# A change to a kernel

A Trainium2 kernel in Tile. Each change is traced through the code before it is run; then its result is given, and at the end why.

## The inputs

From the reference program:

~~~python
D_MODEL = 1024
BATCH = 1
SEQ = 1024
DEPTH = 1
EPS = 1e-5
D_SSD = D_MODEL
SSD_HEAD_DIM = 64
SSD_HEADS = D_SSD // SSD_HEAD_DIM
SSD_GROUPS = 2
SSD_HEADS_PER_GROUP = SSD_HEADS // SSD_GROUPS
SSD_STATE = 128
CONV_WIDTH = 4
CHUNK = 128
D_XBC = D_SSD + 2 * SSD_GROUPS * SSD_STATE
D_ATTN = D_MODEL
ATTN_HEADS = 8
ATTN_QK_DIM = 64
ATTN_V_DIM = D_ATTN // ATTN_HEADS
D_QK = ATTN_HEADS * 2 * ATTN_QK_DIM
Q_BLOCK = 128
D_MIX = D_SSD + D_ATTN
SPLITS = [D_SSD,
          D_SSD + D_XBC,
          D_SSD + D_XBC + SSD_HEADS,
          D_SSD + D_XBC + SSD_HEADS + D_QK,
          D_SSD + D_XBC + SSD_HEADS + 2 * D_QK,
          D_SSD + D_XBC + SSD_HEADS + 2 * D_QK + D_ATTN]
D_IN_PROJ = SPLITS[-1] + D_ATTN
kernel_name = 'hybrid_ssd_diffattn_block'
_drawn_inputs = setup_inputs
def setup_inputs(seed: int = 0) -> dict:
    key = jax.random.key(seed)
    ks = jax.random.split(key, 18)
    f32 = jnp.float32
    x = jax.random.normal(ks[0], (BATCH, SEQ, D_MODEL), f32)
    norm_gain = 1.0 + 0.02 * jax.random.normal(ks[1], (DEPTH, D_MODEL), f32)
    w_in = jax.random.normal(ks[2], (DEPTH, D_MODEL, D_IN_PROJ), f32) * D_MODEL ** -0.5
    conv_w = jax.random.normal(ks[3], (DEPTH, CONV_WIDTH, D_XBC), f32) * CONV_WIDTH ** -0.5
    conv_b = 0.02 * jax.random.normal(ks[4], (DEPTH, D_XBC), f32)
    u = jax.random.uniform(ks[5], (DEPTH, SSD_HEADS), f32)
    dt0 = jnp.exp(u * (math.log(0.1) - math.log(0.001)) + math.log(0.001))
    dt_bias = dt0 + jnp.log(-jnp.expm1(-dt0))
    a_log = jnp.log(jax.random.uniform(ks[6], (DEPTH, SSD_HEADS), f32, 1.0, 16.0))
    d_skip = 1.0 + 0.1 * jax.random.normal(ks[7], (DEPTH, SSD_HEADS), f32)
    ssd_norm_gain = 1.0 + 0.02 * jax.random.normal(ks[8], (DEPTH, D_SSD), f32)
    lambda_q1 = 0.1 * jax.random.normal(ks[9], (DEPTH, ATTN_QK_DIM), f32)
    lambda_k1 = 0.1 * jax.random.normal(ks[10], (DEPTH, ATTN_QK_DIM), f32)
    lambda_q2 = 0.1 * jax.random.normal(ks[11], (DEPTH, ATTN_QK_DIM), f32)
    lambda_k2 = 0.1 * jax.random.normal(ks[12], (DEPTH, ATTN_QK_DIM), f32)
    subln_gain = 1.0 + 0.02 * jax.random.normal(ks[13], (DEPTH, ATTN_V_DIM), f32)
    w_out = jax.random.normal(ks[14], (DEPTH, D_MIX, D_MODEL), f32) * D_MIX ** -0.5
    final_norm_gain = 1.0 + 0.02 * jax.random.normal(ks[15], (D_MODEL,), f32)
    return {'x': x, 'norm_gain': norm_gain, 'w_in': w_in, 'conv_w': conv_w,
            'conv_b': conv_b, 'dt_bias': dt_bias, 'a_log': a_log, 'd_skip': d_skip,
            'ssd_norm_gain': ssd_norm_gain, 'lambda_q1': lambda_q1,
            'lambda_k1': lambda_k1, 'lambda_q2': lambda_q2, 'lambda_k2': lambda_k2,
            'subln_gain': subln_gain, 'w_out': w_out, 'final_norm_gain': final_norm_gain}
def setup_inputs(seed=0):
    import zlib
    import numpy as np
    out = dict(_drawn_inputs(seed))
    spreads = {}
    factors = {'conv_b': 3.783,
     'ssd_norm_gain': 21.381,
     'lambda_q1': 35.295,
     'lambda_k1': 51.372,
     'lambda_k2': 29.048,
     'subln_gain': 39.536,
     'final_norm_gain': 8.181,
     'lambda_q2': 8.0}
    for name, (base, spread) in spreads.items():
        noise = np.random.default_rng([zlib.crc32(name.encode()), seed]).standard_normal(out[name].shape)
        drawn = base * np.exp(spread * noise) if base else spread * noise
        out[name] = __import__('jax').numpy.asarray(drawn.astype(out[name].dtype))
    for name, factor in factors.items():
        out[name] = (out[name] * factor).astype(out[name].dtype)
    return out
~~~

## The kernel

This version passes the check below. Parts that the changes do not touch are left out, as marked.

~~~python
from contextlib import ExitStack
import concourse.bass as bass
import concourse.tile as tile
from concourse import mybir
from concourse._compat import with_exitstack
from concourse.masks import make_identity
F32 = mybir.dt.float32
F32R = mybir.dt.float32r
BF16 = mybir.dt.bfloat16
AF = mybir.ActivationFunctionType
ALU = mybir.AluOpType
AX = mybir.AxisListType
P = 128
S = 1024
D = 1024
NT = S // P
ND = D // P
HALF = 512
EPS = 1e-5
HEADS = 8
DT_COLS = slice(2560, 2576)
B_Z, B_XBC, B_Q, B_K, B_V, B_ZA = 0, 8, 20, 28, 36, 44
N_ROWS = 77
MASKED = -1.0e30
LAMBDA_INIT = 0.8 - 0.6
LN_1024 = 6.931471805599453
SQ_MAX = 3.4028234663852886e38 * 2.0**-24
O_MAX = 1.9e19
# ... lines 29 to 39 left out
):
    nc = tc.nc
    V, A, G, T = nc.vector, nc.scalar, nc.gpsimd, nc.tensor
    dma = nc.sync.dma_start
    const = ctx.enter_context(tc.tile_pool(name="const", bufs=1))
    big = ctx.enter_context(tc.tile_pool(name="big", bufs=1))
    sm = ctx.enter_context(tc.tile_pool(name="sm", bufs=4))
    psum = ctx.enter_context(tc.tile_pool(name="psum", bufs=1, space=bass.MemoryType.PSUM))
    dram = ctx.enter_context(tc.tile_pool(name="dram", bufs=1, space=bass.MemoryType.DRAM))
    def big_tile(tag, bufs, shape, dt=F32, name=None):
        return big.tile(shape, dt, tag=tag, bufs=bufs, name=name or tag)
    def tA(shape, dt=F32, name="tA"):
        return big_tile("A", 4, shape, dt, name)
    def tB(shape, dt=F32, name="tB"):
        return big_tile("B", 3, shape, dt, name)
    def tG(shape, dt=F32, name="tG"):
        return big_tile("G", 13, shape, dt, name)
    def tH(shape, dt=F32, name="tH"):
        return big_tile("H", 5, shape, dt, name)
    def tK(shape, dt=F32, name="tK"):
        return big_tile("K", 4, shape, dt, name)
    def tRaw(name="raw"):
        return big_tile("raw", 2, [P, ND, P], F32, name)
    def ps_mm():
        return psum.tile([P, HALF], F32, tag="mm", bufs=2, name="mm")
    ps_pool = [None]
    def ps_s():
        return ps_pool[0].tile([P, S], F32, tag="S", bufs=2, name="S")
    def ps_1():
        return ps_pool[0].tile([P, HALF], F32, tag="S1", bufs=4, name="S1")
    def ps_t():
        return psum.tile([P, HALF], F32, tag="tp", bufs=1, name="tp")
    def ps_o():
        return psum.tile([P, HALF], F32, tag="o", bufs=1, name="o")
    def bcast(ap, n):
        return bass.AP(ap.tensor, ap.offset, [[0, P], [1, n]])
    xf = x.flatten_outer_dims()
    of = out.flatten_outer_dims()
    w_out2 = w_out.flatten_outer_dims()
    tt_d = {
        (k0, k1): [dram.tile([k1 - k0, P, HALF], F32, name=f"tt_d{k0}_{n}") for n in range(2)]
        for k0, k1 in ((0, 4), (4, 8), (8, 12), (12, 15), (15, 16))
    }
    def tt_of(k, t):
        (k0, _), tiles = next((ks, v) for ks, v in tt_d.items() if ks[0] <= k < ks[1])
        return tiles[t // 4], k - k0
    acs_d = dram.tile([P, P], F32, name="acs_d")
    def load_raw(blocks, name):
        raws = []
        for n, b in enumerate(blocks):
            raw = tRaw(f"raw_{name}{n}")
            dma(raw, w_blocks[b])
            raws.append(raw)
        return raws
    ident = const.tile([P, P], F32, name="ident")
# ... lines 95 to 104 left out
    raw_bc0 = [tA([P, ND, P], name=f"raw_bc0{n}") for n in range(2)]
    for n, raw in enumerate(raw_bc0):
# ... lines 107 to 109 left out
    vecs = const.tile([P, 3, 16], F32, name="vecs")
    dma(vecs, bass.AP(vectors.tensor, vectors.offset, [[0, P], [16, 3], [1, 16]]))
    lams = tK([P, 6, 64], name="lams")
    dma(lams[:, 0:4, :], bass.AP(vectors.tensor, vectors.offset + 48, [[0, P], [64, 4], [1, 64]]))
    half_pow = const.tile([P, 8], F32, name="half_pow")
    V.memset(half_pow, -0.5)
    junk = const.tile([P, P], BF16, name="junk")
    pp = ps_o()
    T.transpose(pp[:, :P], prow, ident)
    cwb = const.tile([P, 60], F32, name="cwb")
    ng = const.tile([P, 8], F32, name="ng")
    A.activation(ng, pp[:, 60:68], AF.Copy)
    A.activation(cwb, pp[:, 0:60], AF.Copy, scale=0.5)
    sg = const.tile([P, 8], F32, name="sg")
    A.activation(sg, pp[:, 68:76], AF.Copy, scale=0.5)
    g8 = const.tile([P, 1], F32, name="g8")
    A.activation(g8, pp[:, 76:77], AF.Copy, scale=0.5 * (1.0 - LAMBDA_INIT))
    ps_pool[0] = tc.tile_pool(name="psum_ssd", bufs=1, space=bass.MemoryType.PSUM)
    phase = ExitStack()
    ps_pool[0] = phase.enter_context(ps_pool[0])
    uh = [big_tile("u", 4, [P, ND, HALF], F32R, f"uh{n}") for n in range(2)]
    ul = [big_tile("u", 4, [P, ND, HALF], F32R, f"ul{n}") for n in range(2)]
    def rsqrt_mean(ss, n, scale, name):
        m = sm.tile([P, n], F32, tag=f"ms{n}", name=f"m_{name}")
        G.tensor_scalar(m, ss, scale, EPS, ALU.mult, ALU.add)
        r = sm.tile([P, n], F32, tag=f"rs{n}", name=f"r_{name}")
        G.tensor_tensor(r, m, half_pow[:, :n], ALU.pow)
        return r
    for half in range(2):
        for t in range(4 * half, 4 * half + 4):
            ss = sm.tile([P, 1], F32, tag="ss1", name=f"ssx{t}")
            A.activation(tH([P, D], BF16, "sqx"), x_t[t], AF.Square, accum_out=ss)
            r = rsqrt_mean(ss, 1, 1.0 / D, f"x{t}")
            V.tensor_scalar(x_t[t], x_t[t], r, None, ALU.mult)
        for d in range(ND):
            pt = ps_t() if d == 4 else ps_o() if d == 5 else ps_1()
            for t in range(4):
                T.transpose(pt[:, t * P : (t + 1) * P], x_t[4 * half + t][:, d * P : (d + 1) * P], ident)
            A.activation(uh[half][:, d, :], pt, AF.Copy, scale=ng[:, d : d + 1])
            V.scalar_tensor_tensor(
                ul[half][:, d, :], pt, ng[:, d : d + 1], uh[half][:, d, :].bitcast(F32), op0=ALU.mult, op1=ALU.subtract
            )
    def load_w(b0, b1, name, raws=None):
        hi = big_tile("whi", 2, [P, ND, 2 * P], F32R, f"hi_{name}")
        lo = big_tile("wlo", 2, [P, ND, 2 * P], F32R, f"lo_{name}")
        for n, raw in enumerate(raws or load_raw((b0, b1), name)):
            cut = slice(n * P, (n + 1) * P)
            A.activation(hi[:, :, cut], raw, AF.Copy)
            V.tensor_tensor(lo[:, :, cut], raw, hi[:, :, cut].bitcast(F32), ALU.subtract)
        return hi, lo
    def proj_ch(w, n, half, ps):
        hi, lo = w
        cut = slice(n * P, (n + 1) * P)
        for d in range(ND):
            T.matmul(ps, hi[:, d, cut], uh[half][:, d, :], start=(d == 0), stop=False)
            T.matmul(ps, hi[:, d, cut], ul[half][:, d, :], start=False, stop=False)
            T.matmul(ps, lo[:, d, cut], uh[half][:, d, :], start=False, stop=(d == ND - 1))
    def proj_tok(w, t, ps):
        hi, lo = w
        half, cut = t // 4, slice((t % 4) * P, (t % 4 + 1) * P)
        for d in range(ND):
            T.matmul(ps, uh[half][:, d, cut], hi[:, d, :], start=(d == 0), stop=False)
            T.matmul(ps, uh[half][:, d, cut], lo[:, d, :], start=False, stop=False)
            T.matmul(ps, ul[half][:, d, cut], hi[:, d, :], start=False, stop=(d == ND - 1))
    tri = const.tile([P, P], F32, name="tri")
    G.memset(tri, 1.0)
# ... lines 176 to 178 left out
    nega = const.tile([P, 16], F32, name="nega")
    A.activation(nega, vecs[:, 1, :], AF.Exp)
    V.tensor_scalar(nega, nega, -1.0, None, ALU.mult)
    def const_tile(name):
        return const.tile([P, NT, 16], F32, name=name)
    def heads_bc(ap):
        return ap.unsqueeze(1).to_broadcast([P, NT, 16])
    dts, acs, ea, dec, cd = (const_tile(n) for n in ("dts", "acs", "ea", "dec", "cd"))
    def flat(ap):
        return ap.rearrange("p t h -> p (t h)")
    dtmp = tH([P, 4, NT, 16], name="dtmp")
    dtv, dta, dtb, dtc = (dtmp[:, n] for n in range(4))
    def find_dt():
        V.scalar_tensor_tensor(dta, dtv, -1.0, dtv, op0=ALU.mult, op1=ALU.min)
        A.activation(dta, dta, AF.Exp)
        V.tensor_scalar(dtb, dta, 2.0, None, ALU.add)
        V.reciprocal(dtb, dtb)
        V.tensor_tensor(dta, dta, dtb, ALU.mult)
        V.tensor_tensor(dtb, dta, dta, ALU.mult)
        V.tensor_scalar(dtc, dtb, 1.0 / 17.0, None, ALU.mult)
        for k in range(7, 0, -1):
            V.scalar_tensor_tensor(dtc, dtc, 1.0 / (2 * k + 1), dtb, op0=ALU.add, op1=ALU.mult)
        V.scalar_tensor_tensor(dtc, dtc, 1.0, dta, op0=ALU.add, op1=ALU.mult)
        V.tensor_scalar(dtv, dtv, 0.0, None, ALU.max)
        V.scalar_tensor_tensor(dts, dtc, 2.0, dtv, op0=ALU.mult, op1=ALU.add)
        V.tensor_tensor(dta, dts, heads_bc(nega), ALU.mult)
        ones = tK([P, P], name="ones")
        V.memset(ones, 1.0)
        pac = ps_1()
        T.matmul(pac[:, 0:P], tri, dta.rearrange("p t h -> p (t h)"), start=True, stop=True)
        T.matmul(pac[:, P : 2 * P], ones, dta.rearrange("p t h -> p (t h)"), start=True, stop=True)
        V.tensor_copy(flat(acs), pac[:, 0:P])
        V.tensor_tensor(flat(dec), pac[:, P : 2 * P], flat(acs), ALU.subtract)
        A.activation(flat(dec), flat(dec), AF.Exp)
        V.tensor_tensor(dec, dec, dts, ALU.mult)
        A.activation(flat(ea), flat(acs), AF.Exp)
        A.activation(flat(cd), pac[:, P : 2 * P], AF.Exp)
        pat = ps_1()
        T.transpose(pat[:, :P], flat(acs), ident)
        acsT = tH([P, P], name="acsT")
        V.tensor_copy(acsT, pat[:, :P])
        dma(acs_d, acsT)
    def conv_proj(w, n, j, half, raw, acc):
        ps = ps_mm()
        proj_ch(w, n, half, ps)
        cut = slice(half * HALF, (half + 1) * HALF)
        A.activation(raw[:, cut], ps, AF.Copy)
        A.activation(acc[:, cut], ps, AF.Identity, bias=cwb[:, 48 + j : 49 + j], scale=cwb[:, 36 + j : 37 + j])
    def conv_taps(j, raw, acc):
        for k in range(1, 4):
            c = 12 * (3 - k) + j
            V.scalar_tensor_tensor(
                acc[:, k:S], raw[:, 0 : S - k], cwb[:, c : c + 1], acc[:, k:S], op0=ALU.mult, op1=ALU.add
            )
        res = tG([P, S], name=f"cv{j}")
        A.activation(raw, acc, AF.Tanh)
        V.scalar_tensor_tensor(res, raw, 1.0, acc, op0=ALU.add, op1=ALU.mult)
        return res
    def conv(w, n, j):
        raw, acc = tB([P, S], name=f"cr{j}"), tB([P, S], name=f"ca{j}")
        for half in range(2):
            conv_proj(w, n, j, half, raw, acc)
        return conv_taps(j, raw, acc)
    def conv_first(w):
        two = [(make([P, S], name=f"cr{j}"), make([P, S], name=f"ca{j}")) for j, make in ((8, tB), (10, tA))]
        for half in range(2):
            for n in range(2):
                conv_proj(w, n, 8 + 2 * n, half, *two[n])
        return [conv_taps(8 + 2 * n, *two[n]) for n in range(2)]
    def h8(ap):
        return ap.unsqueeze(2).to_broadcast([P, 8, 64])
    def v8(ap):
        return ap.rearrange("p (h c) -> p h c", h=8)
    def proj_gate(w, q, z):
        ps = ps_mm()
        for b in range(2):
            proj_tok(w, 2 * q + b, ps[:, b * 256 : (b + 1) * 256])
        psv = ps.rearrange("p (b c) -> p b c", b=2)
        A.activation(z, psv, AF.Tanh, scale=0.5)
        V.scalar_tensor_tensor(z, z, 1.0, psv, op0=ALU.add, op1=ALU.mult)
    def proj_gate_half(w, half, name):
        z = tG([P, 4, 256], name=name)
        for a in range(2):
            proj_gate(w, 2 * half + a, z[:, 2 * a : 2 * a + 2, :])
        return z
    D3 = [(0, 3), (3, 6), (6, 8)]
    NZ = 2 * P + 16
    w_z0 = []
    for d0, d1 in D3:
        hi, lo = (tG([P, d1 - d0, NZ], F32R, f"wz_{n}{d0}") for n in ("hi", "lo"))
        for n, raw in enumerate(raw_z0 + [wdt_raw]):
            cut = slice(n * P, min(NZ, (n + 1) * P))
            if n == 1:
                V.tensor_copy(hi[:, :, cut], raw[:, d0:d1, :])
            else:
                A.activation(hi[:, :, cut], raw[:, d0:d1, :], AF.Copy)
            G.tensor_tensor(lo[:, :, cut], raw[:, d0:d1, :], hi[:, :, cut].bitcast(F32), ALU.subtract)
        w_z0 += [(hi[:, d, :], lo[:, d, :]) for d in range(d1 - d0)]
    def proj_first(half):
        z = tG([P, 4, 256], name=f"z00{half}")
        for t in range(4):
            ps = ps_mm()[:, :NZ]
            cut = slice(t * P, (t + 1) * P)
            for d in range(ND):
                hi, lo = w_z0[d]
                T.matmul(ps, uh[half][:, d, cut], hi, start=(d == 0), stop=False)
                T.matmul(ps, uh[half][:, d, cut], lo, start=False, stop=False)
                T.matmul(ps, ul[half][:, d, cut], hi, start=False, stop=(d == ND - 1))
            A.activation(z[:, t, :], ps[:, :256], AF.Tanh, scale=0.5)
            V.scalar_tensor_tensor(z[:, t, :], z[:, t, :], 1.0, ps[:, :256], op0=ALU.add, op1=ALU.mult)
            V.tensor_tensor(dtv[:, 4 * half + t, :], ps[:, 256:NZ], vecs[:, 0, :], ALU.add)
        return z
    def ssd_group(g):
        hs = slice(8 * g, 8 * g + 8)
        w = load_w(B_XBC + 8 + g, B_XBC + 10 + g, f"bc{g}", raw_bc0 if g == 0 else None)
        if g == 0:
            bT, cT = conv_first(w)
        else:
            bT, cT = conv(w, 0, 8 + g), conv(w, 1, 10 + g)
        b_s = tG([P, NT, P], name=f"b_s{g}")
        cbm = tG([P, NT, P], name=f"cbm{g}")
        for q in range(2):
            pt, po = ps_t(), ps_o()
            for t in range(4):
                cut, cc = slice(t * P, (t + 1) * P), slice((4 * q + t) * P, (4 * q + t + 1) * P)
                T.transpose(pt[:, cut], bT[:, cc], ident)
                T.matmul(po[:, cut], bT[:, cc], cT[:, cc], start=True, stop=True)
            A.activation(b_s[:, 4 * q : 4 * q + 4, :], pt.rearrange("p (t c) -> p t c", t=4), AF.Copy)
            V.tensor_tensor(
                cbm[:, 4 * q : 4 * q + 4, :],
# ... lines 309 to 313 left out
        for k in range(2):
            w = load_w(B_XBC + 4 * g + 2 * k, B_XBC + 4 * g + 2 * k + 1, f"xs{g}{k}")
            for n in range(2):
                xsT.append(conv(w, n, 4 * g + 2 * k + n))
        if g == 0:
            z0 = z_first
        else:
            zw = load_w(B_Z + 4 * g, B_Z + 4 * g + 1, f"z{g}0")
            z0 = [proj_gate_half(zw, half, f"z{g}0{half}") for half in range(2)]
        zw = load_w(B_Z + 4 * g + 2, B_Z + 4 * g + 3, f"z{g}1")
        z1 = {}
        def gate_tok(t, y):
            if t in (0, 2):
                pair = tK([P, 2, 256], name=f"z{g}1{t}")
                proj_gate(zw, t // 2, pair)
                z1.update({t + k: pair[:, k, :] for k in range(2)})
            for k, z in enumerate((z0[t // 4][:, t % 4, :], z1[t])):
                cut = slice(k * 256, (k + 1) * 256)
                V.tensor_tensor(y[:, cut], y[:, cut], z, ALU.mult)
            ss = sm.tile([P, 1], F32, tag="ss1", name=f"ssy{g}{t}")
            tT = tH([P, 4, P], name=f"tT{g}{t}")
            A.activation(tT.rearrange("p k c -> p (k c)"), y, AF.Square, accum_out=ss)
            r = rsqrt_mean(ss, 1, 1.0 / (4 * HALF), f"y{g}{t}")
            A.activation(y, y, AF.Copy, scale=r)
            po = ps_o()
            for k in range(4):
                T.transpose(po[:, k * P : (k + 1) * P], y[:, k * P : (k + 1) * P], ident)
            for k in range(4):
                A.activation(
                    tT[:, k, :], po[:, k * P : (k + 1) * P], AF.Copy, scale=sg[:, 4 * g + k : 4 * g + k + 1]
                )
            td = tt_of(4 * g, t)[0]
            dma(td[:, :, (t % 4) * P : (t % 4 + 1) * P].rearrange("k p s -> p k s"), tT)
        st = None
        for t in range(NT):
# ... lines 349 to 374 left out
            if t > 0:
                pyo = ps_1()
                T.matmul(pyo, cT[:, tc_], st, start=True, stop=True)
            if t < NT - 1:
                V.tensor_tensor(v8(xx[:, 1, :]), v8(pt), h8(dec[:, t, hs]), ALU.mult)
                pst = ps_1()
                T.matmul(pst, b_s[:, t, :], xx[:, 1, :], start=True, stop=True)
                st_new = tK([P, HALF], name=f"st{g}{t}")
                if t == 0:
                    A.activation(st_new, pst, AF.Copy)
                else:
                    G.tensor_tensor(v8(st_new), v8(st), h8(cd[:, t, hs]), ALU.mult)
                    V.tensor_tensor(st_new, st_new, pst, ALU.add)
            V.tensor_tensor(y, y, pyd, ALU.add)
            if t > 0:
                tmp = tH([P, HALF], name=f"yo{g}{t}")
                V.tensor_tensor(v8(tmp), v8(pyo), h8(ea[:, t, hs]), ALU.mult)
                G.tensor_tensor(y, y, tmp, ALU.add)
            if t < NT - 1:
                st = st_new
            if t == 3:
                z1_late = proj_gate_half(zw, 1, f"z{g}11")
                z1.update({4 + k: z1_late[:, k, :] for k in range(4)})
            if t > 0:
                gate_tok(t - 1, y_last)
            y_last = y
        gate_tok(NT - 1, y_last)
    z_first = [proj_first(half) for half in range(2)]
    find_dt()
    for g in range(2):
        ssd_group(g)
    phase.close()
    ps_pool[0] = ctx.enter_context(tc.tile_pool(name="psum_att", bufs=1, space=bass.MemoryType.PSUM))
    dist = tG([P, S], name="dist")
    G.iota(dist, pattern=[[1, S]], base=-(S - P), channel_multiplier=-1, allow_small_or_imprecise_dtypes=True)
    G.affine_select(
        out=dist, in_=dist, compare_op=ALU.is_ge, fill=MASKED, base=S - P, pattern=[[-1, S]], channel_multiplier=1
    )
    V.tensor_tensor(lams[:, 4:6, :], lams[:, 0:2, :], lams[:, 2:4, :], ALU.mult)
    ls = const.tile([P, 2], F32, name="ls")
    V.tensor_reduce(ls, lams[:, 4:6, :], AX.X, ALU.add)
    A.activation(ls, ls, AF.Exp)
    neglam = const.tile([P, 1], F32, name="neglam")
    V.tensor_tensor(neglam, ls[:, 1:2], ls[:, 0:1], ALU.subtract)
    V.tensor_scalar(neglam, neglam, -LAMBDA_INIT, None, ALU.add)
    def proj_qk(h):
        w = load_w(B_Q + h, B_K + h, f"qk{h}")
        scale = 0.125 * 2.0 ** (h + 1)
        qs, ks = [], []
        for half in range(2):
            pq = ps_mm()
            proj_ch(w, 0, half, pq)
            qm = [tG([P, 2, HALF], F32R, name=f"q{h}{half}{m}") for m in range(2)]
            for m in range(2):
                rows, other = slice(64 * m, 64 * m + 64), slice(64 - 64 * m, 128 - 64 * m)
                A.activation(qm[m][rows, 0, :], pq[rows, :], AF.Copy, scale=scale)
                V.scalar_tensor_tensor(
                    qm[m][rows, 1, :], pq[rows, :], scale, qm[m][rows, 0, :].bitcast(F32), op0=ALU.mult, op1=ALU.subtract
# ... lines 433 to 444 left out
    def proj_v(p):
        w = load_w(B_V + 2 * p, B_V + 2 * p + 1, f"v{p}")
        vs = []
        for half in range(2):
            v = tG([P, 4, 256], name=f"v{p}{half}")
            for a in range(2):
                ps = ps_mm()
                for b in range(2):
                    proj_tok(w, 4 * half + 2 * a + b, ps[:, b * 256 : (b + 1) * 256])
                A.activation(v[:, 2 * a : 2 * a + 2, :], ps.rearrange("p (b c) -> p b c", b=2), AF.Copy)
            vs.append(v)
        return vs
    def attend(h, half, qkc, vs):
# ... lines 458 to 461 left out
        sums = sm.tile([P, 2, 4], F32, tag="sums", name=f"sums{h}{half}")
        for ii in range(4):
# ... lines 464 to 466 left out
            small = sm.tile([P, 6], F32, tag="small", name=f"small{h}{i}")
# ... lines 468 to 533 left out
        ss = sm.tile([P, 4], F32, tag="ss4", name=f"sso{h}{half}")
# ... lines 535 to 542 left out
        inv = sm.tile([P, 4], F32, tag="inv", name=f"inv{h}{half}")
        V.reciprocal(inv, sums[:, 0, :])
        V.scalar_tensor_tensor(ss, ss, 2.0 * SQ_MAX, inv, op0=ALU.min, op1=ALU.mult)
        V.tensor_tensor(ss, ss, inv, ALU.mult)
        keep = sm.tile([P, 4], F32, tag="keep", name=f"keep{h}{half}")
        V.scalar_tensor_tensor(keep, ss, SQ_MAX, inv, op0=ALU.is_lt, op1=ALU.mult)
        V.tensor_scalar(ss, ss, SQ_MAX, None, ALU.min)
        r = rsqrt_mean(ss, 4, 2.0**24 / P, f"o{h}{half}")
        V.tensor_tensor(r, r, keep, ALU.mult)
        yield oc, r
    def gate(h, half, normed, z):
        vcut = slice((h % 2) * P, (h % 2 + 1) * P)
        oc, r = normed
        tt = tH([P, HALF], name=f"t{h}{half}")
        for ii in range(4):
            cut = slice(ii * P, (ii + 1) * P)
            V.scalar_tensor_tensor(
                tt[:, cut], oc[:, cut], r[:, ii : ii + 1], z[:, ii, vcut], op0=ALU.mult, op1=ALU.mult
            )
        pt = ps_t()
        for ii in range(4):
            cut = slice(ii * P, (ii + 1) * P)
            T.transpose(pt[:, cut], tt[:, cut], ident)
        tT = tH([P, HALF], name=f"tTa{h}{half}")
        A.activation(tT, pt, AF.Copy, scale=g8)
        td, k = tt_of(8 + h, 4 * half)
        A.dma_start(td[k], tT)
        if h == HEADS - 1 and half == 1:
            with tc.issue_after(s2_found):
                for q in range(2):
                    cut = slice(q * 256, (q + 1) * 256)
                    V.scalar_tensor_tensor(
                        s2[q, 4][:, 3, :], pt[:, cut], g8, s3_last[0][:, cut], op0=ALU.mult, op1=ALU.subtract
                    )
    NB = 8
    t_d = {n: dram.tile([NB, P, HALF] if n == 3 else [NB, 2, P, HALF], F32, name=f"t_d{n}") for n in (1, 2, 3, 4)}
    s3_d = dram.tile([NB, P, HALF], F32, name="s3_d")
    def w_quarter(kh, nh):
        src = w_out2[kh * D : (kh + 1) * D, nh * HALF : (nh + 1) * HALF]
        return src.rearrange("(a p) c -> a p c", p=P)
    def pin(ins):
        return tc.keep_in_program_order(ins)
    def sums_t(k):
        b11, b12, b21, b22 = (tK([P, HALF], name=f"b{i}{j}{k}") for i in range(1, 3) for j in range(1, 3))
        for raw, i, j in ((b22, 1, 1), (b12, 0, 1), (b11, 0, 0), (b21, 1, 0)):
            pin(dma(raw, w_quarter(i, j)[k]))
        yield
        def split(n, b):
            hi = tH([P, HALF], F32R, f"t{n}h{k}")
            A.activation(hi, b, AF.Copy)
            dma(t_d[n][k, 1], hi.bitcast(F32))
            V.tensor_tensor(b.bitcast(F32R), b, hi.bitcast(F32), ALU.subtract)
            dma(t_d[n][k, 0], b)
        t1, t2, t3, t4 = b22, b11, b12, b21
        pin(V.tensor_tensor(t3, t1, t3, ALU.subtract))
        dma(t_d[3][k], t3)
        V.tensor_tensor(t2, t3, t2, ALU.add)
        yield
        pin(V.tensor_tensor(t4, t4, t2, ALU.subtract))
        V.tensor_tensor(t1, t1, t2, ALU.subtract)
        yield
        split(2, t2)
        yield
        split(4, t4)
        split(1, t1)
        yield
    def sums_s(k):
        a11, a21 = ([tK([P, HALF], name=f"a{i}1{k + n}") for n in range(2)] for i in range(1, 3))
        for half, raws in enumerate((a11, a21)):
            for n, raw in enumerate(raws):
                td, j = tt_of(k + n, 4 * half)
                pin(dma(raw, td[j]))
        yield
        pin(V.tensor_tensor(a11[0], a11[0], a21[0], ALU.subtract))
        dma(s3_d[k], a11[0])
        V.tensor_tensor(a11[1], a11[1], a21[1], ALU.subtract)
        dma(s3_d[k + 1], a11[1])
        yield
    sums = [sums_t(k) for k in range(NB)] + [sums_s(k) for k in range(0, NB, 2)]
    def next_sums():
        if sums:
            try:
                next(sums[0])
            except StopIteration:
                sums.pop(0)
                next_sums()
    def raw_tile(shape, dt=F32, name=None):
        return big_tile("raw", 2, shape, dt, name)
    queued = []
    def dma_next(dst, src):
        if queued and queued[0] is not None:
            with tc.issue_after(queued[0]):
                queued[0] = dma(dst, src).ins
        else:
            ins = dma(dst, src).ins
            if queued:
                queued[0] = ins
    def b_tiles(name):
        return [big_tile("u", 4, [P, NB, HALF], F32R, f"{name}_{n}") for n in ("hi", "lo")]
    def prep_b(name, src, makers):
        hi, lo = b_tiles(name)
        k = 0
        for make, n in makers:
            raw = make([P, n, HALF], name=f"r{name}{k}")
            dma_next(raw, src[k : k + n].rearrange("a p c -> p a c"))
            cut = slice(k, k + n)
            A.activation(hi[:, cut, :], raw, AF.Copy)
            V.tensor_tensor(lo[:, cut, :], raw, hi[:, cut, :].bitcast(F32), ALU.subtract)
            k += n
        return hi, lo
    def load_b(name, parts):
        hi, lo = b_tiles(name)
        for k in range(0, NB, 2):
            for n, part in ((1, hi), (0, lo)):
                dma_next(part[:, k : k + 2, :].bitcast(F32), parts[k : k + 2, n].rearrange("a p c -> p a c"))
        return hi, lo
    def load_a(raw, th, kh, q, k0, n):
        k = k0
        while k < k0 + n:
            (b0, b1), tiles = next((ks, v) for ks, v in tt_d.items() if ks[0] <= 8 * kh + k < ks[1])
            e = min(k0 + n, b1 - 8 * kh)
            src = tiles[th][8 * kh + k - b0 : 8 * kh + e - b0, :, q * 256 : (q + 1) * 256]
            dma_next(raw[:, k - k0 : e - k0, :], src.rearrange("k p s -> p k s"))
            k = e
    def prep_a(name, q, cuts, piece):
        hi = big_tile("whi", 2, [P, NB, 256], F32R, f"{name}h{q}")
        lo = big_tile("wlo", 2, [P, NB, 256], F32R, f"{name}l{q}")
        for k0, k1 in zip(cuts, cuts[1:]):
            raw = piece(q, k0, k1 - k0)
            cut = slice(k0, k1)
            A.activation(hi[:, cut, :], raw, AF.Copy)
            V.tensor_tensor(lo[:, cut, :], raw, hi[:, cut, :].bitcast(F32), ALU.subtract)
        return hi, lo
    BY2, BY4, BY4_LAST = (0, 2, 4, 6, 8), (0, 4, 8), (0, 4, 7, 8)
    def piece_of(th, kh, make):
        def piece(q, k0, n):
            raw = make([P, n, 256], name=f"ra{th}{kh}{q}{k0}")
            load_a(raw, th, kh, q, k0, n)
            return raw
        return piece
    def load_s3(raw, q, k0, n):
        dma_next(raw, s3_d[k0 : k0 + n, :, q * 256 : (q + 1) * 256].rearrange("k p s -> p k s"))
    def piece_s3(q, k0, n):
        raw = tK([P, n, 256], name=f"s3{q}{k0}")
        load_s3(raw, q, k0, n)
        return raw
    s2, s3_last = {}, []
    def find_s2():
        s3_last.append(tH([P, HALF], name="s3_last"))
        dma(s3_last[0], s3_d[NB - 1])
        for q in range(2):
            for k0, n in ((0, 4), (4, 3)):
                raw = s2[q, k0] = tA([P, 4, 256], name=f"s2{q}{k0}")
                load_a(raw[:, :n, :], 1, 1, q, k0, n)
                sub = (raw_tile if (q, k0) == (1, 4) else tB)([P, n, 256], name=f"s3b{q}{k0}")
                load_s3(sub, q, k0, n)
                found = V.tensor_tensor(raw[:, :n, :], raw[:, :n, :], sub, ALU.subtract)
        return found.ins
    def piece_s2(q, k0, n):
        return s2[q, k0 // 4 * 4][:, k0 % 4 : k0 % 4 + n, :]
    def piece_s1(q, k0, n):
        raw = piece_of(0, 0, tB)(q, k0, n)
        V.tensor_tensor(raw, raw, s2[q, k0], ALU.add)
        return raw
    def piece_s4(q, k0, n):
        raw = piece_of(0, 1, tB)(q, k0, n)
        V.tensor_tensor(raw, raw, s2[q, k0], ALU.subtract)
        return raw
    def product(a, b, pieces=((0, HALF),)):
        (bh, bl) = b
        for i in range(4):
            th, tl = a[i // 2]
            cut = slice((i % 2) * P, (i % 2 + 1) * P)
            for c0, c1 in pieces if i == 3 else ((0, HALF),):
                ps = ps_mm()
                for k in range(NB):
                    T.matmul(ps[:, c0:c1], th[:, k, cut], bh[:, k, c0:c1], start=(k == 0), stop=False)
                    T.matmul(ps[:, c0:c1], th[:, k, cut], bl[:, k, c0:c1], start=False, stop=False)
                    T.matmul(ps[:, c0:c1], tl[:, k, cut], bh[:, k, c0:c1], start=False, stop=(k == NB - 1))
                yield i, c0, c1, ps[:, c0:c1]
    waiting = []
    def run(h, half, qkc, vs, at):
        unit = attend(h, half, qkc, vs)
        for n in range(4):
            next(unit)
            next_sums()
            if n in at and waiting:
                gate(*waiting.pop(0))
        return next(unit)
    for p in range(HEADS // 2):
        h = 2 * p
        qkc = proj_qk(h)
        vs = proj_v(p)
        even = []
        for half in range(2):
            even.append(run(h, half, qkc, vs, (1,)))
        zw = load_w(B_ZA + 2 * p, B_ZA + 2 * p + 1, f"za{p}")
        last = p == HEADS // 2 - 1
        zs = [proj_gate_half(zw, half, f"za{p}{half}") for half in range(1 if last else 2)]
        qkc = proj_qk(h + 1)
        if last:
            zs.append(proj_gate_half(zw, 1, f"za{p}1"))
        waiting += [(h, half, even[half], zs[half]) for half in range(2)]
        if last:
            with tc.high_priority(-2000):
                b1 = prep_b("b11", w_quarter(0, 0), [(raw_tile, 2)] * 4)
                a1 = [prep_a("a11", q, BY2, piece_of(0, 0, tK)) for q in range(2)]
                b7 = prep_b("t3", t_d[3], [(raw_tile, 2)] * 4)
        for half in range(2):
            at = (2,) if last and half else (2, 3)
            waiting.append((h + 1, half, run(h + 1, half, qkc, vs, at), zs[half]))
    while len(waiting) > 1:
        gate(*waiting.pop(0))
    p1 = [tG([P, 2, HALF], name=f"p1{q}") for q in range(2)]
    for i, _, _, ps in product(a1, b1):
        A.activation(p1[i // 2][:, i % 2, :], ps, AF.Copy)
    a7 = [prep_a("s3", q, BY2, piece_s3) for q in range(2)]
    p7 = [tG([P, 2, HALF], name=f"p7{q}") for q in range(2)]
    for i, _, _, ps in product(a7, b7):
        A.activation(p7[i // 2][:, i % 2, :], ps, AF.Copy)
    b2 = prep_b("b21", w_quarter(1, 0), [(raw_tile, 2)] * 4)
    a2 = [prep_a("a12", q, BY2, piece_of(0, 1, tK)) for q in range(2)]
    b_raws = [(raw_tile, 2), (tK, 1), (tK, 1)] * 2
    xts = []
    for t in range(NT):
        xts.append(tG([P, 2, HALF], name=f"xr{t}"))
        dma(xts[t].rearrange("p n c -> p (n c)"), xf[t * P : (t + 1) * P, :])
    queued.append(None)
    s2_found = find_s2()
    gate(*waiting.pop(0))
    ssf = sm.tile([P, NT, 4], F32, tag="ssf", bufs=1, name="ssf")
    ss = [ssf[:, t, :] for t in range(NT)]
    seen = [0] * NT
    def add(t, n, what, c0=0, c1=HALF):
        xt = xts[t][:, n, c0:c1]
        V.tensor_tensor(xt, xt, what, ALU.add)
    def end_row(t, n, c0=0, c1=HALF):
        xt, k = xts[t][:, n, c0:c1], seen[t]
        seen[t] += 1
        A.activation(tH([P, c1 - c0], BF16, "sqf"), xt, AF.Square, accum_out=ss[t][:, k : k + 1])
        if k == 0:
            V.tensor_scalar(ss[t][:, 0:1], ss[t][:, 0:1], 1.0 / D, EPS, ALU.mult, ALU.add)
        else:
            V.scalar_tensor_tensor(
                ss[t][:, 0:1], ss[t][:, k : k + 1], 1.0 / D, ss[t][:, 0:1], op0=ALU.mult, op1=ALU.add
            )
        if t == NT - 1:
            V.tensor_tensor(xt, xt, fg[:, n * HALF + c0 : n * HALF + c1], ALU.mult)
    def finish(t):
        r = sm.tile([P, 1], F32, tag="rs1", name=f"r_f{t}")
        G.tensor_tensor(r, ss[t][:, 0:1], half_pow[:, :1], ALU.pow)
        for n in range(2):
            xt = xts[t][:, n, :]
            if t < NT - 1:
                V.scalar_tensor_tensor(xt, xt, r, fg[:, n * HALF : (n + 1) * HALF], op0=ALU.mult, op1=ALU.mult)
            elif n == 0:
                V.tensor_scalar(xt, xt, r, None, ALU.mult)
            else:
                A.activation(xt, xt, AF.Copy, scale=r)
            dma(of[t * P : (t + 1) * P, n * HALF : (n + 1) * HALF], xt)
    for i, _, _, ps in product(a2, b2):
        add(i, 0, ps)
        add(i, 0, p1[i // 2][:, i % 2, :])
        end_row(i, 0)
    b6 = load_b("t2", t_d[2])
    a6 = [prep_a("s2", q, BY4_LAST, piece_s2) for q in range(2)]
    for i, _, _, ps in product(a6, b6):
        u = p1[i // 2][:, i % 2, :]
        V.tensor_tensor(u, u, ps, ALU.add)
        add(i, 1, u)
        V.tensor_tensor(u, u, p7[i // 2][:, i % 2, :], ALU.add)
        add(4 + i, 1, u)
        add(4 + i, 0, u)
    fg = tG([P, D], name="fg")
    dma_next(fg, bass.AP(vectors.tensor, vectors.offset + 304, [[0, P], [1, D]]))
    a5 = [prep_a("s1", 0, BY4, piece_s1)]
    b5 = load_b("t1", t_d[1])
    a5.append(prep_a("s1", 1, BY4, piece_s1))
    for i, _, _, ps in product(a5, b5):
        add(i, 1, ps)
        add(4 + i, 1, ps)
        end_row(4 + i, 1)
    b3 = prep_b("b22", w_quarter(1, 1), b_raws)
    a3 = [prep_a("s4", q, BY4, piece_s4) for q in range(2)]
    for i, _, _, ps in product(a3, b3):
        add(i, 1, ps)
        end_row(i, 1)
        finish(i)
    a4 = [prep_a("a22", 0, BY4, piece_of(1, 1, tB))]
    b4 = load_b("t4", t_d[4])
    a4.append(prep_a("a22", 1, BY4, piece_of(1, 1, tB)))
    for i, c0, c1, ps in product(a4, b4, ((0, 256), (256, HALF))):
        add(4 + i, 0, ps, c0, c1)
        end_row(4 + i, 0, c0, c1)
        if c1 == HALF:
            finish(4 + i)
_OUTS = [((1, 1024, 1024), 'float32')]
def kernel(**inputs):
    import numpy as _np
    import concourse.bacc as _bacc
    import concourse.tile as _tile
# ... lines 844 to 848 left out
    packed = {
        "x": inputs["x"],
        "w_blocks": cols.reshape(ND, P, -1, P).transpose(2, 1, 0, 3),
        "w_dt": w_in[:, DT_COLS].reshape(ND, P, 16).transpose(1, 0, 2),
        "w_out": inputs["w_out"],
        "rows": _np.concatenate(
# ... lines 855 to 866 left out
    for name, a in packed.items():
        a = _np.ascontiguousarray(a)
        arrays[f"in_{name}_dram"] = a
        args.append(nc.dram_tensor(f"in_{name}_dram", a.shape, _mybir.dt.from_np(a.dtype), kind="ExternalInput").ap())
    for i, (shape, dtype) in enumerate(_OUTS):
        dt = _mybir.dt.from_np(_np.dtype(dtype))
        args.append(nc.dram_tensor(f"out_{i}_dram", shape, dt, kind="ExternalOutput").ap())
# ... lines 874 to 879 left out
~~~

## The check

Each version is built for the chip and then run in the instruction-level simulator with its race detector on. The run must end, and the outputs must be finite and agree with the reference within bounds. A version can fail by a data race, a semaphore race, a deadlock, NaN or inf, wrong values, a read of memory that it has not written, or a refusal by the build. The simulator fills memory that was never written with NaN and refuses most reads of bytes that still belong to an earlier tile. Tile gives a tile its slot at its first write; tiles of one tag take their slots in the order in which the code first writes them, while other ready work may be reordered; a deadlock over slots is found when the kernel is built. The race detector takes semaphore waits and drains, with what follows from them, as order. Queue order serves between TensorE's matmuls and transposes, except in the row-tile case below; on another engine it does not order a compute instruction's write after an earlier compute instruction's read, whatever the distance. It also counts as data races, when nothing orders them, two engines on one PSUM bank and 32-partition quadrant, reads included; two matmuls from different row tiles of one tiling mode into one bank and quadrant; and two Pool instructions in which different Q7 cores both read or both write the same 16 partitions, the cores being counted from each operand's start partition. A wait on an engine's compute instruction covers its earlier compute instructions. Most reads of SBUF or PSUM bytes last written under another tensor's name are refused, padding included.

## Change 1, to the kernel above

~~~diff
--- before.py
+++ after.py
@@ -135,7 +135,7 @@
         r = sm.tile([P, n], F32, tag=f"rs{n}", name=f"r_{name}")
         G.tensor_tensor(r, m, half_pow[:, :n], ALU.pow)
         return r
-    for half in range(2):
+    def norm(half):
         for t in range(4 * half, 4 * half + 4):
             ss = sm.tile([P, 1], F32, tag="ss1", name=f"ssx{t}")
             A.activation(tH([P, D], BF16, "sqx"), x_t[t], AF.Square, accum_out=ss)
@@ -149,6 +149,7 @@
             V.scalar_tensor_tensor(
                 ul[half][:, d, :], pt, ng[:, d : d + 1], uh[half][:, d, :].bitcast(F32), op0=ALU.mult, op1=ALU.subtract
             )
+    norm(0)
     def load_w(b0, b1, name, raws=None):
         hi = big_tile("whi", 2, [P, ND, 2 * P], F32R, f"hi_{name}")
         lo = big_tile("wlo", 2, [P, ND, 2 * P], F32R, f"lo_{name}")
@@ -239,12 +240,10 @@
         for half in range(2):
             conv_proj(w, n, j, half, raw, acc)
         return conv_taps(j, raw, acc)
-    def conv_first(w):
-        two = [(make([P, S], name=f"cr{j}"), make([P, S], name=f"ca{j}")) for j, make in ((8, tB), (10, tA))]
-        for half in range(2):
-            for n in range(2):
-                conv_proj(w, n, 8 + 2 * n, half, *two[n])
-        return [conv_taps(8 + 2 * n, *two[n]) for n in range(2)]
+    def conv_first():
+        for n in range(2):
+            conv_proj(w_bc0, n, 8 + 2 * n, 1, *bc0[n])
+        return [conv_taps(8 + 2 * n, *bc0[n]) for n in range(2)]
     def h8(ap):
         return ap.unsqueeze(2).to_broadcast([P, 8, 64])
     def v8(ap):
@@ -276,24 +275,34 @@
         w_z0 += [(hi[:, d, :], lo[:, d, :]) for d in range(d1 - d0)]
     def proj_first(half):
         z = tG([P, 4, 256], name=f"z00{half}")
-        for t in range(4):
-            ps = ps_mm()[:, :NZ]
-            cut = slice(t * P, (t + 1) * P)
+        for t0 in (0, 2):
+            two = [(t, (ps_1() if t0 else ps_mm())[:, :NZ]) for t in (t0, t0 + 1)]
             for d in range(ND):
                 hi, lo = w_z0[d]
-                T.matmul(ps, uh[half][:, d, cut], hi, start=(d == 0), stop=False)
-                T.matmul(ps, uh[half][:, d, cut], lo, start=False, stop=False)
-                T.matmul(ps, ul[half][:, d, cut], hi, start=False, stop=(d == ND - 1))
-            A.activation(z[:, t, :], ps[:, :256], AF.Tanh, scale=0.5)
-            V.scalar_tensor_tensor(z[:, t, :], z[:, t, :], 1.0, ps[:, :256], op0=ALU.add, op1=ALU.mult)
-            V.tensor_tensor(dtv[:, 4 * half + t, :], ps[:, 256:NZ], vecs[:, 0, :], ALU.add)
+                for t, ps in two:
+                    cut = slice(t * P, (t + 1) * P)
+                    T.matmul(ps, uh[half][:, d, cut], hi, start=(d == 0), stop=False)
+                    T.matmul(ps, uh[half][:, d, cut], lo, start=False, stop=False)
+                    T.matmul(ps, ul[half][:, d, cut], hi, start=False, stop=(d == ND - 1))
+            for t, ps in two:
+                A.activation(z[:, t, :], ps[:, :256], AF.Tanh, scale=0.5)
+                V.scalar_tensor_tensor(z[:, t, :], z[:, t, :], 1.0, ps[:, :256], op0=ALU.add, op1=ALU.mult)
+                V.tensor_tensor(dtv[:, 4 * half + t, :], ps[:, 256:NZ], vecs[:, 0, :], ALU.add)
         return z
+    z_first = [proj_first(0)]
+    w_bc0 = load_w(B_XBC + 8, B_XBC + 10, "bc0", raw_bc0)
+    bc0 = [(make([P, S], name=f"cr{j}"), make([P, S], name=f"ca{j}")) for j, make in ((8, tB), (10, tA))]
+    conv_proj(w_bc0, 0, 8, 0, *bc0[0])
+    norm(1)
+    conv_proj(w_bc0, 1, 10, 0, *bc0[1])
+    z_first.append(proj_first(1))
+    find_dt()
     def ssd_group(g):
         hs = slice(8 * g, 8 * g + 8)
-        w = load_w(B_XBC + 8 + g, B_XBC + 10 + g, f"bc{g}", raw_bc0 if g == 0 else None)
         if g == 0:
-            bT, cT = conv_first(w)
+            bT, cT = conv_first()
         else:
+            w = load_w(B_XBC + 8 + g, B_XBC + 10 + g, f"bc{g}")
             bT, cT = conv(w, 0, 8 + g), conv(w, 1, 10 + g)
         b_s = tG([P, NT, P], name=f"b_s{g}")
         cbm = tG([P, NT, P], name=f"cbm{g}")
@@ -399,8 +408,6 @@
                 gate_tok(t - 1, y_last)
             y_last = y
         gate_tok(NT - 1, y_last)
-    z_first = [proj_first(half) for half in range(2)]
-    find_dt()
     for g in range(2):
         ssd_group(g)
     phase.close()
@@ -567,6 +574,12 @@
         A.activation(tT, pt, AF.Copy, scale=g8)
         td, k = tt_of(8 + h, 4 * half)
         A.dma_start(td[k], tT)
+        if h == HEADS - 1 and half == 0:
+            hi, lo = a2[0]
+            A.activation(hi[:, NB - 1, :], pt[:, 0:256], AF.Copy, scale=g8)
+            V.scalar_tensor_tensor(
+                lo[:, NB - 1, :], pt[:, 0:256], g8, hi[:, NB - 1, :].bitcast(F32), op0=ALU.mult, op1=ALU.subtract
+            )
         if h == HEADS - 1 and half == 1:
             with tc.issue_after(s2_found):
                 for q in range(2):
@@ -708,9 +721,9 @@
         raw = piece_of(0, 1, tB)(q, k0, n)
         V.tensor_tensor(raw, raw, s2[q, k0], ALU.subtract)
         return raw
-    def product(a, b, pieces=((0, HALF),)):
+    def product(a, b, tiles=range(4), pieces=((0, HALF),)):
         (bh, bl) = b
-        for i in range(4):
+        for i in tiles:
             th, tl = a[i // 2]
             cut = slice((i % 2) * P, (i % 2 + 1) * P)
             for c0, c1 in pieces if i == 3 else ((0, HALF),):
@@ -720,12 +733,13 @@
                     T.matmul(ps[:, c0:c1], th[:, k, cut], bl[:, k, c0:c1], start=False, stop=False)
                     T.matmul(ps[:, c0:c1], tl[:, k, cut], bh[:, k, c0:c1], start=False, stop=(k == NB - 1))
                 yield i, c0, c1, ps[:, c0:c1]
-    waiting = []
+    waiting, a2 = [], []
     def run(h, half, qkc, vs, at):
         unit = attend(h, half, qkc, vs)
         for n in range(4):
             next(unit)
-            next_sums()
+            if h % 2 == 0 or half == 0:
+                next_sums()
             if n in at and waiting:
                 gate(*waiting.pop(0))
         return next(unit)
@@ -748,28 +762,30 @@
                 b1 = prep_b("b11", w_quarter(0, 0), [(raw_tile, 2)] * 4)
                 a1 = [prep_a("a11", q, BY2, piece_of(0, 0, tK)) for q in range(2)]
                 b7 = prep_b("t3", t_d[3], [(raw_tile, 2)] * 4)
+                p1 = [tG([P, 2, HALF], name=f"p1{q}") for q in range(2)]
+                for i, _, _, ps in product(a1, b1):
+                    A.activation(p1[i // 2][:, i % 2, :], ps, AF.Copy)
+                a7 = [prep_a("s3", q, BY2, piece_s3) for q in range(2)]
+                p7 = [tG([P, 2, HALF], name=f"p7{q}") for q in range(2)]
+                for i, _, _, ps in product(a7, b7, (0, 1)):
+                    A.activation(p7[i // 2][:, i % 2, :], ps, AF.Copy)
+                b2 = prep_b("b21", w_quarter(1, 0), [(raw_tile, 2)] * 4)
+                a2.append(prep_a("a12", 0, (0, 2, 4, 6, 7), piece_of(0, 1, tK)))
         for half in range(2):
             at = (2,) if last and half else (2, 3)
             waiting.append((h + 1, half, run(h + 1, half, qkc, vs, at), zs[half]))
     while len(waiting) > 1:
         gate(*waiting.pop(0))
-    p1 = [tG([P, 2, HALF], name=f"p1{q}") for q in range(2)]
-    for i, _, _, ps in product(a1, b1):
-        A.activation(p1[i // 2][:, i % 2, :], ps, AF.Copy)
-    a7 = [prep_a("s3", q, BY2, piece_s3) for q in range(2)]
-    p7 = [tG([P, 2, HALF], name=f"p7{q}") for q in range(2)]
-    for i, _, _, ps in product(a7, b7):
-        A.activation(p7[i // 2][:, i % 2, :], ps, AF.Copy)
-    b2 = prep_b("b21", w_quarter(1, 0), [(raw_tile, 2)] * 4)
-    a2 = [prep_a("a12", q, BY2, piece_of(0, 1, tK)) for q in range(2)]
     b_raws = [(raw_tile, 2), (tK, 1), (tK, 1)] * 2
-    xts = []
-    for t in range(NT):
-        xts.append(tG([P, 2, HALF], name=f"xr{t}"))
-        dma(xts[t].rearrange("p n c -> p (n c)"), xf[t * P : (t + 1) * P, :])
+    xts = [tG([P, 2, HALF], name=f"xr{t}") for t in range(NT)]
+    def load_x(t0):
+        for t in range(t0, t0 + 4):
+            dma_next(xts[t].rearrange("p n c -> p (n c)"), xf[t * P : (t + 1) * P, :])
     queued.append(None)
+    load_x(0)
     s2_found = find_s2()
     gate(*waiting.pop(0))
+    squares = ps_o()
     ssf = sm.tile([P, NT, 4], F32, tag="ssf", bufs=1, name="ssf")
     ss = [ssf[:, t, :] for t in range(NT)]
     seen = [0] * NT
@@ -779,7 +795,7 @@
     def end_row(t, n, c0=0, c1=HALF):
         xt, k = xts[t][:, n, c0:c1], seen[t]
         seen[t] += 1
-        A.activation(tH([P, c1 - c0], BF16, "sqf"), xt, AF.Square, accum_out=ss[t][:, k : k + 1])
+        A.activation(squares[:, : c1 - c0], xt, AF.Square, accum_out=ss[t][:, k : k + 1])
         if k == 0:
             V.tensor_scalar(ss[t][:, 0:1], ss[t][:, 0:1], 1.0 / D, EPS, ALU.mult, ALU.add)
         else:
@@ -800,11 +816,18 @@
             else:
                 A.activation(xt, xt, AF.Copy, scale=r)
             dma(of[t * P : (t + 1) * P, n * HALF : (n + 1) * HALF], xt)
-    for i, _, _, ps in product(a2, b2):
-        add(i, 0, ps)
-        add(i, 0, p1[i // 2][:, i % 2, :])
-        end_row(i, 0)
+    def end_p2(tiles):
+        for i, _, _, ps in product(a2, b2, tiles):
+            add(i, 0, ps)
+            add(i, 0, p1[i // 2][:, i % 2, :])
+            end_row(i, 0)
+    end_p2((0, 1))
+    for i, _, _, ps in product(a7, b7, (2, 3)):
+        A.activation(p7[i // 2][:, i % 2, :], ps, AF.Copy)
+    a2.append(prep_a("a12", 1, BY2, piece_of(0, 1, tK)))
     b6 = load_b("t2", t_d[2])
+    load_x(4)
+    end_p2((2, 3))
     a6 = [prep_a("s2", q, BY4_LAST, piece_s2) for q in range(2)]
     for i, _, _, ps in product(a6, b6):
         u = p1[i // 2][:, i % 2, :]
@@ -831,7 +854,7 @@
     a4 = [prep_a("a22", 0, BY4, piece_of(1, 1, tB))]
     b4 = load_b("t4", t_d[4])
     a4.append(prep_a("a22", 1, BY4, piece_of(1, 1, tB)))
-    for i, c0, c1, ps in product(a4, b4, ((0, 256), (256, HALF))):
+    for i, c0, c1, ps in product(a4, b4, pieces=((0, 256), (256, HALF))):
         add(4 + i, 0, ps, c0, c1)
         end_row(4 + i, 0, c0, c1)
         if c1 == HALF:
~~~

### Trace

1. The hunks, in the diff's order.
 - `for half` becomes `def norm(half)`, with `norm(0)` called at once. Among the tags it touches are H, u, S1, tp and o.
 - `conv_first` loses its half 0 and its tiles, and uses `w_bc0` and `bc0`.
 - `proj_first` runs tokens in pairs, two on tag mm and two on tag S1. The calls to it, `load_w` for bc0, two half-0 `conv_proj`, `norm(1)` and `find_dt` now stand before `ssd_group`.
 - `gate` for head 7, half 0 writes block 7 of `a2[0]` from `pt`.
 - `product` takes `tiles`, and `pieces` moves to a keyword.
 - `run` skips `next_sums` for odd heads with half 1.
 - Product 1, the s3 operand, two tiles of product 7, `b2` and `a2[0]` move into the high-priority block before head 7. They touch tags K, whi, wlo, u, G and mm.
 - `load_x` splits the x loads. `squares` is a PSUM tile of tag o. Product 2 and the rest of product 7 are split after `find_s2`.

2. PSUM in the paired `proj_first`. For t0=0, two mm tiles are open at once, each in its own bank, since a [P, 512] F32 tile is 2 KiB. Does one `start` clear the other's sum? The Trainium skill's PSUM page limits the clearing to the bank holding the output. The output is 272 columns, inside one bank, so each sum keeps its bits. For t0=2, two of the four S1 banks serve likewise. Bank total is mm 2 + tp 1 + o 1 + S1 4 = 8, unchanged.

3. Early slots. `dtmp` (tag H, 5 slots) is first written in `proj_first(0)` and held to `find_dt`. `norm(1)` needs H for `sqx`, and four slots remain for tiles that are each released after one instruction. `cr8` and `ca8` take two of three B slots before `norm(1)`; `cr10` and `ca10` take A slots after it. The tags of `x_t` are in lines left out, so a conflict there cannot be judged.

4. Data of the first phase. `proj_first(0)` reads only `uh[0]` and `ul[0]`, written by `norm(0)`. `conv_proj(w_bc0, 0, 8, 0, ...)` also reads half 0 only. `proj_first(1)` and the half-1 convolutions follow `norm(1)`. `find_dt` reads all eight `dtv` rows after both calls. Each `raw[:, cut]` is written before `conv_taps` reads the full width.

5. New writes in `gate`. `hi[:, NB - 1, :]` is [P, 256] F32R in SBUF from `pt[:, 0:256]` in PSUM by ScalarE. The `lo` write has one PSUM tensor input, one SBUF tensor input and a [P, 1] scalar, so VectorE may take it. `prep_a` with cuts (0, 2, 4, 6, 7) covers blocks 0 to 6, so block 7 is complete in both tiles before `end_p2` reads them. The arithmetic matches `tT = pt * g8`.

6. Who writes blocks 0 to 6 of `a2[0]`? `piece_of(0, 1, tK)` calls `load_a` with th=0, kh=1, so `tt_of` index 8 + k. The last piece is k0=6, n=1: index 14, in the tile for (12, 15), row 2. Its writer is `A.dma_start(td[k], tT)` in `gate` with h=6, half=0. The question is whether that gate is traced earlier.

7. The queue of gates by hand. In p=0, `waiting` gets (0,0) and (0,1). `run(1,0)` pops both at n=2 and n=3, then (1,0) is appended. `run(1,1)` pops (1,0), then (1,1) is appended. In p=1, `run(2,0)` pops (1,1) at n=1. The pattern repeats. In p=3, `run(6,0)` pops (5,1) and `run(6,1)` finds nothing. Then `waiting += ...` puts in (6,0) and (6,1). The high-priority block comes next, and the loop that calls `run(7, ...)` stands after it. So gate (6,0) is traced at n=2 of `run(7,0)`, after the read of index 14.

8. Can scheduling mend that? Dependencies follow the traced accesses, so the earlier read and the later write form a write-after-read edge. Priority changes the choice among ready instructions and does not turn that edge round. Row 2 of that th=0 DRAM tile is still unwritten when `dma_next` copies it; rows 0 and 1 were written by heads 4 and 5. The copied piece is then consumed by the `A.activation(hi[:, cut, :], raw, AF.Copy)` of `prep_a`.

9. The count of `next_sums`. `sums_t` has 5 yields, times 8 is 40 calls; `sums_s` has 2 yields, times 4 is 8 calls; the total is 48, since an exhausted generator passes on at once. Before the diff, heads 0 to 6 gave 14 units of 4 = 56 calls ahead of the block. Now even heads give 8 units (32 calls) and heads 1, 3, 5 with half 0 give 3 units (12 calls): 44 calls. Calls 41 to 44 finish `sums_s(0)` and `sums_s(2)`. Calls 45 to 48, for `sums_s(4)` and `sums_s(6)`, fall in `run(7,0)`.

10. Effect on the moved s3 operand. `a7 = [prep_a("s3", q, BY2, piece_s3) ...]` in the block reads `s3_d[0:2]`, `[2:4]`, `[4:6]`, `[6:8]`. Rows 4 to 7 have no earlier writer: `dma(s3_d[k], a11[0])` for k=4 and 6 is traced later. This read precedes the one in step 7. `t_d[3]` is complete after 40 calls, so `b7` is sound.

11. Remaining places. In whi, `a2[0]` follows `a7[0]` and needs only tiles 0 and 1 of product 7. In u, `b2` replaces `b1`, and `b6` comes after `b7`'s last product. `squares` is F32 in bank o, a legal ScalarE target. The G total in head 7 rests on left-out lines of `proj_qk`.

12. Weighing. Steps 9 and 10 give a read of four `s3_d` rows that nothing has written, and step 7 a second such read of head 6's block. Both hold on every schedule, because both follow from trace order. The s3 read should be met first. The unwritten bytes would carry NaN onward if the read itself were let through, so the forecast is a read of never-written memory, with NaN as its visible trace.

Verdict before the run: it reads memory that it has not written, or goes out of bounds (chance of passing: 4 in 100).

### Result

The version produced NaN or inf.

~~~text
NonfiniteError: s3_d_3100 has 65536 nan elements, 100%
~~~

## Trying a fix

Steps 9 and 10 found this: `s3_d_3100` is `s3_d`, and 65536 = 2 x 128 x 256 fits one `piece_s3` read of rows 4-5 or 6-7. Step 7's read of index 14 is mended too, by letting `gate` write block 6.

~~~diff
--- before.py
+++ after.py
@@ -575,9 +575,9 @@
         td, k = tt_of(8 + h, 4 * half)
         A.dma_start(td[k], tT)
-        if h == HEADS - 1 and half == 0:
+        if h >= HEADS - 2 and half == 0:
             hi, lo = a2[0]
-            A.activation(hi[:, NB - 1, :], pt[:, 0:256], AF.Copy, scale=g8)
+            A.activation(hi[:, h, :], pt[:, 0:256], AF.Copy, scale=g8)
             V.scalar_tensor_tensor(
-                lo[:, NB - 1, :], pt[:, 0:256], g8, hi[:, NB - 1, :].bitcast(F32), op0=ALU.mult, op1=ALU.subtract
+                lo[:, h, :], pt[:, 0:256], g8, hi[:, h, :].bitcast(F32), op0=ALU.mult, op1=ALU.subtract
             )
         if h == HEADS - 1 and half == 1:
@@ -739,5 +739,5 @@
         for n in range(4):
             next(unit)
-            if h % 2 == 0 or half == 0:
+            if h % 2 == 0 or half == 0 or h > 4:
                 next_sums()
             if n in at and waiting:
@@ -771,5 +771,5 @@
                     A.activation(p7[i // 2][:, i % 2, :], ps, AF.Copy)
                 b2 = prep_b("b21", w_quarter(1, 0), [(raw_tile, 2)] * 4)
-                a2.append(prep_a("a12", 0, (0, 2, 4, 6, 7), piece_of(0, 1, tK)))
+                a2.append(prep_a("a12", 0, (0, 2, 4, 6), piece_of(0, 1, tK)))
         for half in range(2):
             at = (2,) if last and half else (2, 3)
~~~

`run(5, 1)` adds four calls, so 32 + 12 + 4 = 48 stand before the block and all eight `s3_d` rows are written. Blocks 0 to 5 of `a2[0]` come from finished heads; `gate` supplies 6 and 7 before `end_p2`. The new risk is that head 6's `pt` holds the one tp bank until `a2[0]` has its slot. The block is traced earlier, so no cycle shows in the printed lines. Left-out lines of `attend` keep some doubt. Chance of passing: 82 in 100.

The patched version passed the check.

The pass confirms that the two mends together suffice. No run tried them apart, so neither the index 14 read nor its cure is proven singly. The patch cures the order. It gives up the pacing of `sums_s(4)` and `sums_s(6)` inside `run(7, 0, ...)` and ties head 6's gate to the slot of `a2[0]`. The likely freedom from a slot cycle rested partly on left-out lines of `attend`; the build found none. The patched version was not run on a chip.

## Why change 1 failed

The deciding rule is Tile's: when the reader is traced before the writer, the dependencies only hold the write behind the read, and priority does not turn them round. A chip would be harmed too: those rows would supply whatever bytes lay in DRAM. Before the change, the s3 read stood after both runs of head 7, so 64 calls preceded it, and the `a12` read stood after both gates of head 6.

The trace in hindsight. Steps 9 and 10 decided it, and the recount agrees. Step 4 is false in "`proj_first(0)` reads only `uh[0]` and `ul[0]`": it also reads `w_z0` and `vecs[:, 0, :]`, which does not alter the finding. Step 1's tag list for the moved block omits `raw`, which `b2` takes through `raw_tile`. The verdict's kind was also off: the run reported NaN, which step 12 named only as the visible trace, for the case that the read itself were let through. The second fault, of steps 6 to 8, stands in the code, but the message does not show it; the patched version lacks it, since `gate` itself writes block 6. The pass also settles, for the simulator, the doubts on left-out lines in step 3 (tags of `x_t`) and step 11 (tag G, `proj_qk`).

To carry over. When a consumer is moved earlier, or the generator calls that trace its producer are thinned, count the calls made before the new read against the yields needed for every row it loads.
